# A change to a kernel

A Trainium2 kernel in raw Bass. Each change is traced through the code before it is run; then its result is given, and at the end why.

## The inputs

From the reference program:

~~~python
D_MODEL = 1024
BATCH = 1
SEQ = 256
DEPTH = 1
CHUNK = 64
M_HEADS = 4
M_HEAD_DIM = D_MODEL // M_HEADS
M_WIDTH = M_HEADS * M_HEAD_DIM
CONV_K = 4
SGU_BLOCK = 128
SGU_GROUPS = 4
SGU_WIDTH = D_MODEL
SGU_GROUP_DIM = SGU_WIDTH // SGU_GROUPS
D_FF = 2816
PROJ_SIZES = (M_WIDTH, M_WIDTH, M_WIDTH, M_WIDTH, M_HEADS, M_HEADS, 2 * SGU_WIDTH, D_MODEL, D_MODEL)
N_PROJ = 4 * M_WIDTH + 2 * M_HEADS + 2 * SGU_WIDTH + 2 * D_MODEL
RMS_EPS = 1e-6
LN_EPS = 1e-5
DEPTH_2 = 2
N_EVEN = (DEPTH_2 + 1) // 2
N_ODD = DEPTH_2 // 2
N_SUB = 3
FFN_RES = 0.5
D_FF_2 = ((8 * D_MODEL // 3 + 127) // 128) * 128
POOL_WINDOWS = (2, 4, 8, 16)
POOL_GROUPS = len(POOL_WINDOWS)
POOL_DIM = D_MODEL // 2
POOL_GROUP_DIM = POOL_DIM // POOL_GROUPS
D_SSM = D_MODEL
SSD_HEADDIM = 64
SSD_HEADS = D_SSM // SSD_HEADDIM
SSD_GROUPS = 2
D_STATE = 128
CONV_DIM = D_SSM + 2 * SSD_GROUPS * D_STATE
SSD_CHUNK = 128
IN_AB = POOL_DIM + D_SSM + CONV_DIM + SSD_HEADS
OUT_AB = POOL_DIM + D_SSM
def setup_inputs(seed=0):
    out = dict(first_inputs(seed))
    for name, value in second_inputs(seed + 1).items():
        if name != "x":
            out[name + "_2"] = value
    return out
def setup_inputs(seed=0):
    import zlib
    import numpy as np
    out = dict(_drawn_inputs(seed))
    spreads = {}
    factors = {'mlstm_conv_b': 8.0,
     'mlstm_b_igate': 8.0,
     'mlstm_head_norm_g': 4.352,
     'sgu_norm_g': 4.095,
     'sgu_norm_b': 8.0,
     'ffn2_norm_g': 3.075,
     'pool_scale_2': 7.122,
     'ssd_conv_b_2': 8.0,
     'ssd_d_2': 8.0,
     'ssd_norm_g_2': 4.354,
     'mla_q_norm_g_2': 8.0,
     'mla_kv_norm_g_2': 8.0}
    for name, (base, spread) in spreads.items():
        noise = np.random.default_rng([zlib.crc32(name.encode()), seed]).standard_normal(out[name].shape)
        drawn = base * np.exp(spread * noise) if base else spread * noise
        out[name] = __import__('jax').numpy.asarray(drawn.astype(out[name].dtype))
    for name, factor in factors.items():
        out[name] = (out[name] * factor).astype(out[name].dtype)
    return out
~~~

## The kernel

This version passes the check below. Parts that the changes do not touch are left out, as marked.

~~~python
import numpy as np
import concourse.bass as bass
from concourse import mybir
from contextlib import ExitStack
P = 128
T = 256
W = T + 2
D = 1024
KD = D // P
DFF = 2816
STEPS = DFF // 256
BLK = 2048
SLOTS = 3
# ... lines 14 to 16 left out
MLA_H, NOPE, ROPE = 16, 64, 32
DQ = NOPE + ROPE
NEG = -1.0e30
RMS_EPS, LN_EPS = 1e-6, 1e-5
FFN_BLOCKS = 3 * STEPS
MIX1_IN, MIX1_OUT = 32, 4
MIX2_IN, MIX2_OUT = 12, 6
MIX3_IN, MIX3_UQ, MIX3_UKV, MIX3_OUT = 4, 8, 2, 4
PHASES = [("ffn", 0, FFN_BLOCKS), ("mix1", 0, MIX1_IN + MIX1_OUT), ("ffn", 1, FFN_BLOCKS), ("final", 0, 0),
          ("ffn", 2, FFN_BLOCKS), ("mix2", 0, MIX2_IN + MIX2_OUT), ("ffn", 3, FFN_BLOCKS),
          ("ffn", 4, FFN_BLOCKS), ("mix3", 0, MIX3_IN + MIX3_UQ + MIX3_UKV + MIX3_OUT), ("ffn", 5, FFN_BLOCKS),
# ... lines 28 to 34 stand in the diff
PARAMS = [("g_ffn1", 8), ("g_mix", 8), ("g_ffn2", 8), ("g_final", 8), ("conv_w1", 64), ("conv_b1", 16),
          ("b_i", 1), ("b_f", 1), ("head_g", 8), ("sgu_bs", 128), ("mod_b", 144), ("norm_g2", 48),
          ("pool_scale", 4), ("conv_w2", 48), ("conv_b2", 12), ("dt_bias", 1), ("a_log", 1), ("ssd_d", 8),
          ("ssd_g", 8), ("q_g", 6), ("kv_g", 2), ("g_final2", 8), ("c", 8), ("w_if", 512), ("w_dt", 128),
          ("w_krope", 768), ("pool_w", 512), ("sgu_wT", 512)]
CONSTS = [("ident", 128), ("maskT", 128), ("ones", 128), ("rope_perm", 96), ("inv_freq", 1),
          ("pool_fix", 64), ("row_of3", 16)]
def offsets(table):
    at, o = {}, 0
    for name, width in table:
# ... lines 45 to 47 left out
def build_program(nc, a_x, a_pos, a_stream, a_mod, a_params, a_consts, a_sgu, a_out, phases=PHASES):
# ... lines 49 to 51 left out
    P_AT, P_N = offsets(PARAMS)
    C_AT, C_N = offsets(CONSTS)
    first_block, b0 = [], 0
    for _, _, nb in phases:
        first_block.append(b0)
        b0 += nb
    N_BLOCKS = b0
    N_GROUPS = sum(MOD_GROUPS[i] for kind, i, _ in phases if kind == "ffn")
    with ExitStack() as ctx:
# ... lines 61 to 63 left out
        def sem(name):
            if name not in sems:
                sems[name] = ctx.enter_context(nc.semaphore(name))
            return sems[name]
        raw = sb("raw", [P, SLOTS, BLK])
        whi = sb("whi", [P, SLOTS, BLK], F32R)
        wlo = sb("wlo", [P, SLOTS, BLK], F32R)
# ... lines 71 to 79 left out
        xm_wide = sb("xm", [P, KD, W])
        xm = xm_wide[:, :, 0:T]
# ... lines 82 to 84 left out
        xh = sb("xh", [P, KD, T], F32R)
        xl = sb("xl", [P, KD, T], F32R)
# ... lines 87 to 95 left out
        cols = sb("cols", [P, 72])
# ... lines 97 to 102 left out
        (_, _, y) = region(y_gap=([P, 16, T], F32), y_gap2=([P, 256], F32), y_tiles=([P, KD, T], F32))
        bank = [ctx.enter_context(nc.psum_tensor(f"bank{i}", [P, 512], F32)) for i in range(8)]
        ACC = bank[0:4]
        GATE, UP, STAT, MODP = bank[4:8]
        def pair(b):
            return b[:, :].rearrange("p (m t) -> p m t", m=2)
        def prm(name):
            lo, hi = P_AT[name]
            return params[:, lo:hi]
        def cst(name):
            lo, hi = C_AT[name]
            return consts[:, lo:hi]
        ident, ones = cst("ident"), cst("ones")
        def slot_of(n0):
            return n0 % SLOTS
        def use_of(n0, i=0, per=0):
            return n0 // SLOTS + (per // SLOTS) * i
        def act_split(act, n0, i=0, per=0):
# ... lines 121 to 124 left out
            if n0 >= SLOTS:
                act.wait_ge(sem("w_used"), n0 - SLOTS + 1 + per * i)
            act.activation(whi[:, s, :], raw[:, s, :], ACT.Copy).then_inc(sem("w_hi_ready"), 1)
        def dve_split(dve, n0, i=0, per=0):
# ... lines 129 to 132 left out
            dve.tensor_tensor(wlo[:, s, :], raw[:, s, :], whi[:, s, :].bitcast(F32), ALU.subtract)\
               .then_inc(sem("w_lo_ready"), 1)
# ... lines 135 to 146 left out
        def act_split_halves(act, n):
# ... lines 148 to 152 left out
            if b >= SLOTS:
                act.wait_ge(sem("w_used"), b - SLOTS + 1)
            act.activation(whi[:, s, 0:H], raw[:, s, 0:H], ACT.Copy).then_inc(sem("w_half_ready"), 1)
            act.activation(whi[:, s, H:BLK], raw[:, s, H:BLK], ACT.Copy).then_inc(sem("w_hi_ready"), 1)
        def dve_split_half(dve, n, half):
            if norm_block(n) is None:
                return
            b = norm_block(n)
            s = slot_of(b)
            if half == 0:
                dve.wait_ge(sem("w_half_ready"), halves_index[n] + 1)
                dve.tensor_tensor(wlo[:, s, 0:H], raw[:, s, 0:H], whi[:, s, 0:H].bitcast(F32), ALU.subtract)
                return
            c0, c1 = ((H, 3 * H // 2), (3 * H // 2, BLK))[half - 1]
            dve.wait_ge(sem("w_hi_ready"), b + 1)
            ins = dve.tensor_tensor(wlo[:, s, c0:c1], raw[:, s, c0:c1], whi[:, s, c0:c1].bitcast(F32), ALU.subtract)
            if half == 2:
                ins.then_inc(sem("w_lo_ready"), 1)
        PASSES = ((0, 0), (0, 1), (1, 0))
        def pe_in(pe, n0, out, i=0, per=0, first_pass_waits=None, beside=None):
            s = slot_of(n0)
            pe.wait_ge(sem("w_lo_ready"), n0 + 1 + per * i)
            if first_pass_waits is not None:
                for part in range(2):
                    for k in range(KD):
                        pe.wait_ge(sem(("xn_rounded", "xn_split")[part]), first_pass_waits + k + 1)
                        for m in range(2):
                            c = k * 256 + m * P
                            for w in ((whi, wlo) if part == 0 else (whi,)):
                                last = pe.matmul(out[:, m, :], w[:, s, c:c + P], (xh, xl)[part][:, k, :],
                                                 start=(part == 0 and k == 0 and m == 0 and w is whi),
                                                 stop=(part == 1 and k == KD - 1), skip_group_check=True)
                last.then_inc(sem("w_used"), 1)
                return
            for m in range(2):
                for k in range(KD):
                    for j, (wp, ap) in enumerate(PASSES):
                        last = pe.matmul(out[:, m, :], (whi, wlo)[wp][:, s, k * 256 + m * P:k * 256 + m * P + P],
                                         (xh, xl)[ap][:, k, :], start=(k == 0 and j == 0), stop=(k == KD - 1 and j == 2))
                    if beside is not None and k % 4 == 3 and (m, k) != (1, 7):
                        beside(2 * m + k // 4)
# ... lines 194 to 199 stand in the diff
            s = slot_of(n0)
            pe.wait_ge(sem("w_lo_ready"), n0 + 1)
            for tt in range(2):
                for k in range(KD):
                    for j, (wp, ap) in enumerate(PASSES):
                        last = pe.matmul(out[:, tt, :], (xh, xl)[ap][:, k, tt * P:tt * P + P],
                                         (whi, wlo)[wp][:, s, k * 256:k * 256 + 256],
                                         start=(k == 0 and j == 0), stop=(k == KD - 1 and j == 2))
            last.then_inc(sem("w_used"), 1)
        def pe_out(pe, n0, hi, lo, first, last_block, i=0, per=0, acc=ACC, banks_free=None, between=None, beside=None):
            s = slot_of(n0)
            pe.wait_ge(sem("w_lo_ready"), n0 + 1 + per * i)
            for d in range(KD):
                if d == 4 and between is not None:
                    between()
                if d == 4 and banks_free is not None:
                    pe.wait_ge(sem(banks_free[0]), banks_free[1])
                for kt in range(2):
                    for j, (wp, ap) in enumerate(PASSES):
                        c = kt * D + d * P
                        mm = pe.matmul(pair(acc[d // 2])[:, d % 2, :], (whi, wlo)[wp][:, s, c:c + P],
                                       (hi, lo)[ap][:, kt, :], start=(first and d % 2 == 0 and kt == 0 and j == 0),
                                       stop=(last_block and kt == 1 and j == 2), skip_group_check=True)
                if last_block and d + 1 in [hi for _, hi in X_TILES[:-1]]:
                    mm.then_inc(sem("acc_ready"), 1)
                if beside is not None and d in (1, 3, 5):
                    beside(d // 2)
            mm.then_inc(sem("w_used"), 1)
            if beside is not None:
                beside(3)
        def dve_residual(dve, n, r, last, scale=None, gain=None, acc=ACC):
            dve_split_half(dve, next_stage(n), 0)
            for b, (k0, k1) in enumerate(X_TILES):
                if b < X_STEPS - 1:
                    dve.wait_ge(sem("acc_ready"), (X_STEPS - 1) * r + b + 1)
                else:
                    dve.wait_ge(sem("w_used"), last + 1)
                if gain is None:
                    dve.scalar_tensor_tensor(out=x[:, k0:k1, :], in0=pair(acc[k0 // 2])[:, k0 % 2:k0 % 2 + k1 - k0, :],
                                             scalar=scale, in1=x[:, k0:k1, :], op0=ALU.mult, op1=ALU.add)\
                       .then_inc(sem("x_updated"), 1)
                else:
                    for k in range(k0, k1):
                        ins = dve.scalar_tensor_tensor(out=x[:, k, :], in0=pair(acc[k // 2])[:, k % 2, :],
                                                       scalar=gain[:, k:k + 1], in1=x[:, k, :], op0=ALU.mult, op1=ALU.add)
                    ins.then_inc(sem("x_updated"), 1)
                if next_stage(n) in FACTOR_LATER:
                    if b == 2:
                        dve_split_half(dve, next_stage(n), 1)
                elif next_stage(n) in pair_index and b in PAIRS_BEHIND:
                    for p in PAIRS_BEHIND[b]:
                        dve_pair(dve, next_stage(n), p)
        def next_stage(n):
            return n + 2 if phases[n + 1][0] == "final" and n + 2 < len(phases) else n + 1
# ... lines 254 to 265 stand in the diff
                    act.wait_ge(sem(f"x_loaded{k0 // 4}"), 16)
# ... lines 267 to 276 stand in the diff
            if n == AFTER_FINAL:
# ... lines 278 to 285 stand in the diff
            if split:
                for k in range(KD):
                    act.wait_ge(sem("xn_ready"), ready_before[n] + k + 1)
                    if shift is None:
                        ins = act.activation(xh[:, k, :], xm[:, k, :], ACT.Copy)
                    else:
                        ins = act.activation(xh[:, k, :], xm[:, k, :], ACT.Identity, bias=shift[:, k:k + 1])
                    ins.then_inc(sem("xn_rounded"), 1)
        def pe_keep_warm(pe, n, count):
# ... lines 295 to 309 stand in the diff
            pe.wait_ge(sem("sum_cols_ready"), 2)
            for b, (k0, k1) in enumerate(X_TILES):
                pe.wait_ge(sem("x_squared"), X_STEPS * ni + b + 1)
                for k in range(k0, k1):
                    for tt in range(2):
                        c = T + 2 * tt
                        mm = pe.matmul(STAT[:, c:c + 2], xm[:, k, tt * P:tt * P + P], sum_cols[:, k, :],
                                       start=(k == 0 and tt == 0), stop=(k == KD - 1), skip_group_check=True)
            mm.then_inc(sem("x_summed"), 1)
        def pe_norm(pe, n):
            ni = norm_index[n]
            if n == 0:
                pe.wait_ge(sem("eps_ready"), 4)
            else:
                pe.wait_ge(sem("silu_done"), STEPS * sum(kind == "ffn" for kind, _, _ in phases[:n]))
# ... lines 325 to 331 left out
            pe_keep_warm(pe, n, 24 if n == AFTER_FINAL else 10)
            pe.wait_ge(sem("rstd_ready"), ni + 1)
            for tt in range(2):
                c = tt + 2 if n == AFTER_FINAL else tt
                mm = pe.matmul(STAT[:, tt * P:tt * P + P], rstd[:, c:c + 1].to_broadcast([P, P]), ident,
                               start=(tt == 0), stop=True, skip_group_check=True)
            mm.then_inc(sem("rstd_spread"), 1)
            if n == AFTER_FINAL:
                for tt in range(2):
                    mm = pe.matmul(MODP[:, tt * P:tt * P + P], rstd[:, tt:tt + 1].to_broadcast([P, P]), ident,
                                   start=(tt == 0), stop=True, skip_group_check=True)
                mm.then_inc(sem("final_step"), 1)
            if phases[n][0] != "final":
                pe_keep_warm(pe, n, 18)
        def dve_norm(dve, n, g, shift=None, split=True):
            ni = norm_index[n]
            dve_split_half(dve, n, 1 if n else 0)
            if n == AFTER_FINAL:
                dve.wait_ge(sem("x_summed"), ni + 1)
                dve.tensor_scalar(std[:, 0:2], STAT[:, T:T + 4:2], RMS_EPS, None, ALU.add).then_inc(sem("final_step"), 1)
# ... lines 352 to 355 left out
            dve.wait_ge(sem("std_ready"), ni + 1)
# ... lines 357 to 361 left out
            if not split:
                for b, (k0, k1) in enumerate(X_TILES):
                    dve.wait_ge(sem("xn_rounded"), 8 * len(split_index) + b + 1)
                    dve.tensor_tensor(y[:, k0:k1, :], y[:, k0:k1, :], over(STAT[:, 0:T], [P, k1 - k0, T]), ALU.mult)\
                       .then_inc(sem("x_updated"), 1)
                return
            for k in range(KD):
                ins = dve.scalar_tensor_tensor(out=xm[:, k, :], in0=x[:, k, :], scalar=g[:, k:k + 1],
                                               in1=STAT[:, 0:T], op0=ALU.mult, op1=ALU.mult)
                ins.then_inc(sem("xn_ready"), 1)
            if phases[n][0] == "mix2":
                dve.tensor_copy(cols[64:80, 70:71], prm("dt_bias")[0:16, :])
            if phases[n][0] in ("mix2", "mix3"):
                dve.tensor_copy(xm_wide[:, :, T:W], shift.unsqueeze(2).to_broadcast([P, KD, 2])).then_inc(sem("shift_column"), 1)
            for k in range(KD):
                dve.wait_ge(sem("xn_rounded"), 8 * split_index[n] + k + 1)
                if shift is None:
                    ins = dve.tensor_tensor(xl[:, k, :], xm[:, k, :], xh[:, k, :].bitcast(F32), ALU.subtract)
                else:
                    ins = dve.scalar_tensor_tensor(out=xl[:, k, :], in0=xm[:, k, :], scalar=shift[:, k:k + 1],
                                                   in1=xh[:, k, :].bitcast(F32), op0=ALU.add, op1=ALU.subtract)
                ins.then_inc(sem("xn_split"), 1)
            if n in MOD_OF:
                layer, j = MOD_OF[n]
                dve.wait_ge(sem("x_updated"), X_STEPS * (last_stage(n) + 1))
# ... lines 387 to 390 left out
        def act_rounded_gain(act, n):
            g = prm(GAIN_OF[n])
            if n == 0:
                act.activation(std[:, 8:9], cols[:, 64:65], ACT.Sqrt)
                act.wait_ge(sem("gain_loaded"), 16)
                act.wait_ge(sem("x_loaded0"), 16)
                for k in range(4):
                    act.activation(xh[:, k, :], x[:, k, :], ACT.Identity, scale=g[:, k:k + 1]).then_inc(sem("xn_rounded"), 2)
                return
            for b, (k0, k1) in enumerate(X_TILES):
                act.wait_ge(sem("x_updated"), X_STEPS * (last_stage(n) + 1) - X_STEPS + b + 1)
                for k in range(k0, k1):
# ... lines 403 to 409 stand in the diff
        def dve_remainder(dve, n, k):
            g = prm(GAIN_OF[n])
            dve.scalar_tensor_tensor(out=xl[:, k, :], in0=x[:, k, :], scalar=g[:, k:k + 1],
                                     in1=xh[:, k, :].bitcast(F32), op0=ALU.mult, op1=ALU.subtract).then_inc(sem("xn_split"), 1)
        def dve_first_remainders(dve):
            g = prm(GAIN_OF[0])
            dve.wait_ge(sem("gain_loaded"), 16)
            for k in range(2):
                dve.wait_ge(sem("xn_rounded"), 2 * k + 2)
                dve_remainder(dve, 0, k)
            dve.wait_ge(sem("x_loaded1"), 16)
            for k in range(4, 8):
                dve.tensor_scalar(xh[:, k, :], x[:, k, :], g[:, k:k + 1], None, ALU.mult).then_inc(sem("xn_ready"), 1)
                if k < 6:
                    dve.wait_ge(sem("xn_rounded"), 2 * k - 2)
# ... lines 425 to 428 left out
        def dve_remainders(dve, n):
            for k in range(KD):
                dve.wait_ge(sem("xn_rounded"), 8 * split_index[n] + k + 1)
# ... lines 432 to 434 left out
        def dve_fold_squares(dve, n):
            i = N_PAIRS * pair_index[n]
            dve.wait_ge(sem("x_squared"), X_STEPS * norm_index[n] + X_STEPS)
            for step, w in enumerate((4, 2, 1)):
                if step:
                    dve.wait_ge(sem("x_paired"), i + step)
                dve.tensor_tensor(xm[:, 0:w, :], xm[:, 0:w, :], xm[:, w:2 * w, :], ALU.add)\
                   .then_inc(sem("x_paired"), 1 if step < 2 else N_PAIRS - 2)
        def pe_mean_squares(pe, n):
            if n == 0:
                pe.wait_ge(sem("consts_loaded"), 16)
            pe.wait_ge(sem("x_paired"), N_PAIRS * pair_index[n] + N_PAIRS)
            pe.matmul(STAT[:, 0:T], ones, xm[:, 0, :], start=True, stop=True, skip_group_check=True).then_inc(sem("x_summed"), 1)
# ... lines 448 to 454 left out
        def dve_factor(dve, n):
            dve.wait_ge(sem("std_ready"), norm_index[n] + 1)
            dve.reciprocal(rstd[:, :], std[:, :]).then_inc(sem("rstd_ready"), 1)
        def dve_final_inside(dve):
            g = prm("g_final")
            dve.wait_ge(sem("final_step"), 3)
            for k in range(KD):
                ins = dve.scalar_tensor_tensor(out=x[:, k, :], in0=x[:, k, :], scalar=g[:, k:k + 1], in1=MODP[:, 0:T],
                                               op0=ALU.mult, op1=ALU.mult)
                if k + 1 in [k1 for _, k1 in X_TILES]:
                    ins.then_inc(sem("x_updated"), 1)
        AFTER_FINAL = 4
        norm_index = {n: n - (n > 3) for n in range(len(phases)) if n != 3}
        pair_index = {n: i for i, n in enumerate(n for n in norm_index if n != AFTER_FINAL)}
        spread_index = {n: i for i, n in enumerate(n for n in norm_index if n not in FACTOR_LATER)}
        later_index = {n: i for i, n in enumerate(FACTOR_LATER)}
        split_index = {}
        for n, (kind, idx, _) in enumerate(phases):
# ... lines 473 to 483 left out
        GAIN_OF = {0: "g_ffn1", 1: "g_mix", 2: "g_ffn2", 3: "g_final", 10: "g_final2"}
        def dve_gain(dve, n):
            if n in MOD_OF:
                layer, j = MOD_OF[n]
                g = prm("norm_g2")[:, (3 * layer + j // 3) * KD:(3 * layer + j // 3 + 1) * KD]
                ins = dve.scalar_tensor_tensor(out=gmod[:, :], in0=mod_col(layer, j + 1), scalar=1.0, in1=g,
                                               op0=ALU.add, op1=ALU.mult)
                if n == AFTER_FINAL:
                    dve.memset(sum_cols[:, :, 0:1], 1.0).then_inc(sem("sum_cols_ready"), 1)
                    dve.tensor_tensor(sum_cols[:, :, 1], prm("g_final"), prm("g_final"), ALU.mult).then_inc(sem("sum_cols_ready"), 1)
                    ins.then_inc(sem("gmod_ready"), 1)
                    dve.wait_ge(sem("gmod_ready"), 1)
                    ins = dve.tensor_tensor(gmod[:, :], gmod[:, :], prm("g_final"), ALU.mult)
                ins.then_inc(sem("gmod_ready"), 1)
        def dve_phase_norm(dve, n):
# ... lines 499 to 502 left out
            else:
                dve_norm(dve, n, prm(GAIN_OF[n]), None, split=(n != 10))
        def dve_phase_residual(dve, n):
            last = first_block[n] + phases[n][2] - 1
            acc = ACC if phases[n][0] == "ffn" else MIX_ACC
            if n in MOD_OF:
                dve.wait_ge(sem("gres_ready"), 1 + sum(m < n for m in MOD_OF))
                dve_residual(dve, n, residual_index[n], last, gain=gres, acc=acc)
            else:
                dve_residual(dve, n, residual_index[n], last, acc=acc, scale=0.5 if n != 1 else 1.0)
        def pe_ffn(pe, n, f, groups):
            F0, S0 = first_block[n], STEPS * f
            pe_norm(pe, n)
# ... lines 516 to 523 stand in the diff
                pe_in(pe, b, pair(GATE), i, 6)
                if apart:
                    pe_apart(pe, STAT[:, 0:P])
                pe.wait_ge(sem("hid_ready"), S0 + 1 + q + 2 * i)
                pe_in(pe, b + 1, pair(UP), i, 6)
                pe.wait_ge(sem("hid_split"), S0 + 1 + q + 2 * i)
                return b + 2
            def turn(i, first):
                for q in range(2):
                    b = step(q, i, first and q == 0)
# ... lines 534 to 539 left out
        def pe_start_warm(pe, count):
            for _ in range(count):
                pe.matmul(GATE[:, 0:P], row_parts[:, 0:P], row_parts[:, 0:P], start=True, stop=True)
        def pe_first_block(pe, out):
            s = slot_of(0)
            for part, (w, xs) in enumerate(((whi, xh), (whi, xl), (wlo, xh))):
                if part == 2:
                    pe.wait_ge(sem("w_lo_ready"), 1)
                for k in range(KD):
                    if part == 0 and k == 0:
                        pe.wait_ge(sem("w_half_ready"), 1)
                    if part == 0 and k == 4:
                        pe_start_warm(pe, 12)
                        pe.wait_ge(sem("w_hi_ready"), 1)
                    if part == 0:
                        pe.wait_ge(sem("xn_rounded" if k < 4 else "xn_ready"), 2 * k + 2 if k < 4 else k - 3)
                    if part == 1:
                        pe.wait_ge(sem("xn_split"), k + 1)
                    for m in range(2):
                        c = k * 256 + m * P
                        mm = pe.matmul(out[:, m, :], w[:, s, c:c + P], xs[:, k, :], start=(part == 0 and k == 0 and m == 0),
                                       stop=(part == 2 and k == KD - 1), skip_group_check=True)
            mm.then_inc(sem("w_used"), 1)
        def pe_ffn_later(pe, n, f, groups):
# ... lines 564 to 567 left out
            else:
                pe_in(pe, F0, pair(ACC[0]), first_pass_waits=8 * split_index[n])
            pe_in(pe, F0 + 1, pair(ACC[1]))
            pe_mean_squares(pe, n)
            def turn(i, first):
                for q in range(2):
# ... lines 574 to 577 left out
                    if first and q == 0:
                        pe.wait_ge(sem("std_ready"), norm_index[n] + 1)
# ... lines 580 to 594 left out
        def pe_mod_fold(pe, n, f, groups):
            pe.wait_ge(sem("mod_summed"), group0[f] + groups)
            pe.wait_ge(sem("fold_ready"), 1)
            if n == AFTER_FINAL:
                pe.wait_ge(sem("x_updated"), X_STEPS * n)
# ... lines 600 to 604 left out
        def act_ffn_later(act, n, f):
# ... lines 606 to 608 left out
            if n == 0:
                act.wait_ge(sem("w_loaded_part"), 16)
                act.activation(whi[:, 0, 0:H], raw[:, 0, 0:H], ACT.Copy).then_inc(sem("w_half_ready"), 1)
                act.wait_ge(sem("w_loaded0"), 16)
                act.activation(whi[:, 0, H:BLK], raw[:, 0, H:BLK], ACT.Copy).then_inc(sem("w_hi_ready"), 1)
# ... lines 614 to 633 left out
            if n == 0:
                act.wait_ge(sem("params_loaded"), 16)
                act.activation(c_act[:, :], prm("c"), ACT.Silu).then_inc(sem("c_ready"), 1)
# ... lines 637 to 649 left out
        def dve_ffn_later(dve, n, f, groups):
# ... lines 651 to 666 left out
            def scale_gate(s, src, block, i=0, per=0, ps=0):
                dve.wait_ge(sem("w_used"), block + 1 + per * i)
# ... lines 669 to 671 left out
            def post(s, src, block, parity, i=0, per=0, ps=0, between=None):
                dve.wait_ge(sem("w_used"), block + 1 + per * i)
# ... lines 674 to 684 left out
            dve.wait_ge(sem("rstd_ready"), norm_index[n] + 1)
# ... lines 686 to 690 left out
            def mod_block(q, g0, i):
                s = q % 2
                dve.wait_ge(sem(f"mod_loaded{s}"), 16 * (2 * g0 + q // 2 + 1) + 32 * i)
                for t in range(2):
                    k = 2 * q + t
                    if k == 0:
                        ins = dve.tensor_scalar(mod_acc[:, :], mod_raw[:, s, 0:D], c_act[:, 0:1], None, ALU.mult)
                    else:
                        dve.wait_ge(sem("mod_step"), 8 * g0 + k + 8 * i)
                        ins = dve.scalar_tensor_tensor(out=mod_acc[:, :], in0=mod_raw[:, s, t * D:t * D + D],
                                                       scalar=c_act[:, k:k + 1], in1=mod_acc[:, :],
                                                       op0=ALU.mult, op1=ALU.add)
                    ins.then_inc(sem("mod_step"), 1)
# ... lines 704 to 738 left out
        def act_ffn(act, n, f, groups):
# ... lines 740 to 743 left out
            if n == 0:
                act_split(act, 1)
                act.wait_ge(sem("params_loaded"), 16)
                act.activation(c_act[:, :], prm("c"), ACT.Silu).then_inc(sem("c_ready"), 1)
            act_split(act, F0 + 2)
            def silu(gate_block, i=0, per=0):
                act.wait_ge(sem("w_used"), gate_block + 1 + per * i)
                act.activation(gate[:, :, :], pair(GATE), ACT.Silu).then_inc(sem("silu_done"), 1)
# ... lines 752 to 774 left out
        def dve_ffn(dve, n, f, groups):
# ... lines 776 to 787 left out
            def post(up_block, s, parity, i=0, per=0, ps=0):
                dve.wait_ge(sem("silu_done"), s + 1 + ps * i)
                dve.wait_ge(sem("w_used"), up_block + 1 + per * i)
                if s > 0:
                    dve.wait_ge(sem("hid_split"), s + ps * i)
                dve.tensor_tensor(hid[:, :, :], gate[:, :, :], pair(UP), ALU.mult).then_inc(sem("hid_ready"), 1)
# ... lines 794 to 796 left out
            def mod_block(q, g0, i):
                s = q % 2
                dve.wait_ge(sem(f"mod_loaded{s}"), 16 * (2 * g0 + q // 2 + 1) + 32 * i)
                for t in range(2):
                    k = 2 * q + t
                    if k == 0:
                        ins = dve.tensor_scalar(mod_acc[:, :], mod_raw[:, s, 0:D], c_act[:, 0:1], None, ALU.mult)
                    else:
                        dve.wait_ge(sem("mod_step"), 8 * g0 + k + 8 * i)
                        ins = dve.scalar_tensor_tensor(out=mod_acc[:, :], in0=mod_raw[:, s, t * D:t * D + D],
                                                       scalar=c_act[:, k:k + 1], in1=mod_acc[:, :],
                                                       op0=ALU.mult, op1=ALU.add)
                    ins.then_inc(sem("mod_step"), 1)
# ... lines 810 to 877 left out
        def dve_row_parts(dve, name, src, n, width=T, into=row_parts, done=0):
            step = sem(name)
            for i, p0 in enumerate((0, 32, 64)):
                part, rest = into[p0:p0 + n, 0:width], src if i == 0 else std[p0:p0 + n, 0:width]
                dve.tensor_copy(part, rest).then_inc(step, 1)
                if i < 2:
                    dve.wait_ge(step, done + 2 * i + 1)
                    dve.tensor_tensor(std[p0 + 32:p0 + 32 + n, 0:width], rest, part, ALU.subtract).then_inc(step, 1)
                    dve.wait_ge(step, done + 2 * i + 2)
        def pe_row(pe, out, h, c0, c1, start, parts=row_parts):
            return pe.matmul(out, row_of3[:, h:h + 1].to_broadcast([96, P]), parts[:, c0:c1], start=start, stop=True,
                             skip_group_check=True)
# ... lines 890 to 897 left out
        _, merged_hi, _, merged_lo = region(
# ... lines 899 to 903 left out
        def pe_mix1(pe, n, _):
# ... lines 905 to 925 left out
            def head_a(h):
# ... lines 927 to 930 left out
                for st in range(2):
                    for k in range(2):
                        mm = pe.matmul(ACC[0][:, 256 * st:256 * st + T - P * st], qk[:, 8 + 2 * h + k, st * P:st * P + P],
                                       qk[:, 2 * h + k, st * P:T], start=(st == 0 and k == 0), stop=(k == 1),
                                       skip_group_check=True)
# ... lines 936 to 944 left out
            def head_b(h):
# ... lines 946 to 954 left out
                for e in range(2):
                    c = h * DH_M + e * P
                    pe.matmul(ACC[2][:, e * T:e * T + T], v_tok[:, 0, c:c + P], p[:, 0:T], start=(e == 0), stop=False,
                              skip_group_check=True)
# ... lines 959 to 1001 left out
            for j in range(MIX1_IN):
                blk(j, **({"first_pass_waits": 8 * split_index[n]} if j == 0 else {}))
# ... lines 1004 to 1025 left out
        def act_mix1(act, n, _):
# ... lines 1027 to 1030 left out
            def row_chain():
                act.wait_ge(sem("rows_ready"), 1)
                act.wait_ge(sem("m1_masked"), 1)
                for row, p0, bias in ((0, 0, prm("b_i")), (1, 32, prm("b_f"))):
                    act.activation(r[0:4, row, 0:P], MODP[p0:p0 + 4, 0:P], ACT.Identity, bias=bias[p0:p0 + 4, :])
                    act.activation(r[0:4, row, P:T], MODP[64 + p0:68 + p0, P:T], ACT.Identity,
                                   bias=cols[64 + p0:68 + p0, 70:71]).then_inc(sem("m1_row"), 1)
# ... lines 1038 to 1040 left out
                act.activation(r[0:4, 2, :], r[0:4, 2, :], ACT.Exp, scale=-1.0).then_inc(sem("m1_row"), 1)
# ... lines 1042 to 1066 left out
                    act.wait_ge(sem("w_used"), F0 + j + 1)
# ... lines 1068 to 1076 left out
                act.wait_ge(sem("w_used"), F0 + j + 1)
# ... lines 1078 to 1310 left out
        def pe_mix2(pe, n, _):
# ... lines 1312 to 1353 left out
            def turn_x():
                pe.wait_ge(sem("m2_silu"), 4)
                for q in range(4):
                    tt, half = q // 2, q % 2
# ... lines 1358 to 1360 left out
            def cb_products():
                pe.wait_ge(sem("m2_silu"), 6)
                for g in range(2):
                    pe.wait_ge(sem("m2_x_tok"), g + 1)
                    pe.matmul(ACC[g][:, 0:T], xbc[:, 8 + g, 0:P], xbc[:, 10 + g, :], start=True, stop=True,
                              skip_group_check=True)
                    pe.matmul(ACC[g][:, 256:384], xbc[:, 8 + g, P:T], xbc[:, 10 + g, P:T], start=False, stop=True,
                              skip_group_check=True).then_inc(sem("m2_cb"), 1)
# ... lines 1369 to 1413 left out
            for b in range(MIX2_OUT):
                if b < 2:
# ... lines 1416 to 1418 left out
                    hi, lo = cat_hi[:, 2 * b:2 * b + 2, :], cat_lo[:, 2 * b:2 * b + 2, :]
                else:
                    pe.wait_ge(sem("m2_split"), b - 1)
                    hi, lo = xh[:, 2 * b - 4:2 * b - 2, :], xl[:, 2 * b - 4:2 * b - 2, :]
# ... lines 1423 to 1427 left out
        def act_mix2(act, n, _):
# ... lines 1429 to 1431 left out
            def row_chain():
                act.wait_ge(sem("rows_ready"), 2)
                for p0 in (0, 64):
                    ins = act.activation(cols[p0:p0 + 16, 67:68], MODP[64:80, T:T + 1], ACT.Identity, bias=cols[64:80, 70:71])
# ... lines 1436 to 1450 left out
                    act.wait_ge(sem("w_used"), F0 + j + 1)
# ... lines 1452 to 1460 left out
                act.wait_ge(sem("w_used"), F0 + j + 1)
# ... lines 1462 to 1476 left out
            for j in range(MIX2_IN):
                if 1 <= j < 10:
                    act_split(act, F0 + j + 2)
                if j >= 10:
                    if j == 11:
                        for g in range(4):
                            act.wait_ge(sem("m2_pooled"), g // 2 + 1)
                            act.activation(cat_hi[:, g, :], pair(POOLED[g // 2])[:, g % 2, :], ACT.Identity,
                                           scale=prm("pool_scale")[:, g:g + 1]).then_inc(sem("m2_cat_hi"), 1)
# ... lines 1486 to 1536 left out
        def dve_pooling(dve, g0):
# ... lines 1538 to 1557 left out
            for g in (g0, g0 + 1):
                s = xm[:, 4 * ((g + 1) % 2) + g, :]
                ins = dve.scalar_tensor_tensor(out=xm[:, g, :], in0=s, scalar=1.0 / (2 << g), in1=pu[:, g, :],
                                               op0=ALU.mult, op1=ALU.subtract)
                ins.then_inc(sem("m2_pool_d") if g == 3 else done, 1)
        def dve_mix2(dve, n, _):
# ... lines 1564 to 1644 left out
            def normalise(g):
# ... lines 1646 to 1648 left out
                for k in range(4 * g, 4 * g + 4):
                    ins = dve.scalar_tensor_tensor(out=xm[:, k, :], in0=xm[:, k, :], scalar=prm("ssd_g")[:, k:k + 1],
# ... lines 1651 to 1690 left out
        (_, pos_i, pos_f, turns_t, ang) = region(tab_gap=([P, 16, T], F32), tab_pos=([P, T], I32),
                                                 tab_pos_f=([P, T], F32), tab_turns=([P, T], F32), tab_angle=([P, 2, T], F32))
        SCALE = float(DQ) ** -0.5
# ... lines 1694 to 1707 left out
        def act_split_q(act, b):
            s = slot_of(b)
            act.wait_ge(sem(f"w_loaded{s}"), 16 * use_of(b) + 16)
            act.wait_ge(sem("w_used"), b - SLOTS + 1)
            for i in range(2):
                ins = act.activation(q_parts(whi, b)[i], q_parts(raw, b)[i], ACT.Copy)
            ins.then_inc(sem("w_hi_ready"), 1)
        def dve_split_q(dve, b):
            dve.wait_ge(sem("w_hi_ready"), b + 1)
            for i in range(2):
                ins = dve.tensor_tensor(q_parts(wlo, b)[i], q_parts(raw, b)[i], q_parts(whi, b)[i].bitcast(F32), ALU.subtract)
            ins.then_inc(sem("w_lo_ready"), 1)
# ... lines 1720 to 1764 left out
        def pe_mix3(pe, n, _):
# ... lines 1766 to 1789 left out
                pe.wait_ge(sem("w_lo_ready"), b + 1)
# ... lines 1791 to 1800 left out
                mm.then_inc(sem("w_used"), 1)
            def uv():
                b = F0 + UKV0 + 1
                s = slot_of(b)
                pe.wait_ge(sem("w_lo_ready"), b + 1)
                pe.wait_ge(sem("m3_evac"), MIX3_IN)
                for q in range(4):
                    tt, half = q // 2, q % 2
# ... lines 1809 to 1820 left out
                mm.then_inc(sem("w_used"), 1)
# ... lines 1822 to 1828 left out
                        pe.wait_ge(sem("w_lo_ready"), b + 1 + (i > 0))
                    elif r == 0:
                        pe.wait_ge(sem("w_lo_ready"), b + 2)
# ... lines 1832 to 1940 left out
                act.wait_ge(sem("w_used"), F0 + j + 1)
# ... lines 1942 to 1963 left out
            act.wait_ge(sem("w_used"), F0 + UKV0 + 1)
# ... lines 1965 to 1996 left out
                    act.wait_ge(sem("w_used"), F0 + UQ0 + 2 * g + max(r, 1))
# ... lines 1998 to 2087 left out
            dve.wait_ge(sem("w_used"), F0 + UKV0 + 2)
# ... lines 2089 to 2143 left out
        PE = {"ffn": lambda pe, n, f: (pe_ffn_later if n in FACTOR_LATER else pe_ffn)(pe, n, f, MOD_GROUPS[f]), "final": lambda pe, n, f: n in norm_index and pe_norm(pe, n),
              "mix1": pe_mix1, "mix2": pe_mix2, "mix3": pe_mix3}
# ... lines 2146 to 2148 left out
        DVE = {"ffn": lambda e, n, f: (dve_ffn_later if n in FACTOR_LATER else dve_ffn)(e, n, f, MOD_GROUPS[f]), "final": lambda e, n, f: n in norm_index and dve_phase_norm(e, n),
               "mix1": dve_mix1, "mix2": dve_mix2, "mix3": dve_mix3}
# ... lines 2151 to 2164 left out
                sp.wait_ge(sem("w_lo_ready"), s - SLOTS + 1 + SLOTS * turn)
# ... lines 2166 to 2177 left out
                sp.wait_ge(sem("x_updated"), X_STEPS * (len(phases) - 1) + b + 1)
# ... lines 2179 to 2299 left out
    half = ROPE // 2
# ... lines 2301 to 2333 left out
~~~

## The check

Each version is built for the chip and then run in the instruction-level simulator with its race detector on. The run must end, and the outputs must be finite and agree with the reference within bounds. A version can fail by a data race, a semaphore race, a deadlock, NaN or inf, wrong values, a read of memory that it has not written, or a refusal by the build. The simulator fills memory that was never written with NaN and refuses most reads of bytes that still belong to an earlier tile. The race detector takes semaphore waits and drains, with what follows from them, as order. Queue order serves between TensorE's matmuls and transposes, except in the row-tile case below; on another engine it does not order a compute instruction's write after an earlier compute instruction's read, whatever the distance. It also counts as data races, when nothing orders them, two engines on one PSUM bank and 32-partition quadrant, reads included; two matmuls from different row tiles of one tiling mode into one bank and quadrant; and two Pool instructions in which different Q7 cores both read or both write the same 16 partitions, the cores being counted from each operand's start partition. A wait on an engine's compute instruction covers its earlier compute instructions. Most reads of SBUF or PSUM bytes last written under another tensor's name are refused, padding included.

## Change 1, to the kernel above

~~~diff
--- before.py
+++ after.py
@@ -28,7 +28,7 @@
           ("final", 1, 0)]
 TABLES_AT = 7
 FACTOR_LATER = (0, 2)
-X_TILES = ((0, 2), (2, 4), (4, 6), (6, 8))
+X_TILES = ((0, 2), (2, 4), (4, 6), (6, 7), (7, 8))
 X_STEPS = len(X_TILES)
 MOD_GROUPS = {0: 3, 1: 3, 2: 4, 3: 4, 4: 4, 5: 0}
 GAIN_AFTER_STORE = (7,)
@@ -194,6 +194,24 @@
             last.then_inc(sem("w_used"), 1)
             if beside is not None:
                 beside(3)
+        def pe_two_blocks(pe, n, outs):
+            F0 = first_block[n]
+            for part in range(2):
+                for j, out in enumerate(outs):
+                    s = slot_of(F0 + j)
+                    if part == 0:
+                        pe.wait_ge(sem("w_lo_ready"), F0 + j + 1)
+                    for k in range(KD):
+                        if j == 0:
+                            pe.wait_ge(sem(("xn_rounded", "xn_split")[part]), 8 * split_index[n] + k + 1)
+                        for m in range(2):
+                            c = k * 256 + m * P
+                            for w in ((whi, wlo) if part == 0 else (whi,)):
+                                last = pe.matmul(out[:, m, :], w[:, s, c:c + P], (xh, xl)[part][:, k, :],
+                                                 start=(part == 0 and k == 0 and m == 0 and w is whi),
+                                                 stop=(part == 1 and k == KD - 1), skip_group_check=True)
+                    if part == 1:
+                        last.then_inc(sem("w_used"), 1)
         def pe_apart(pe, out):
             pe.matmul(out, ident_b[:, :], ident_b[:, :], start=True, stop=True, skip_group_check=True)
         def pe_tok(pe, n0, out):
@@ -254,12 +272,16 @@
         def last_stage(n):
             return n - 2 if phases[n - 1][0] == "final" else n - 1
         N_PAIRS = sum(k1 - k0 == 2 for k0, k1 in X_TILES)
-        PAIRS_BEHIND = {1: (0,), 2: (1,), 3: (2, 3)}
+        PAIRS_BEHIND = {1: (0,), 2: (1,), 4: (2,)}
         def dve_pair(dve, n, p):
             dve.wait_ge(sem("x_squared"), X_STEPS * norm_index[n] + p + 1)
             dve.tensor_tensor(xm[:, 2 * p, :], xm[:, 2 * p, :], xm[:, 2 * p + 1, :], ALU.add).then_inc(sem("x_paired"), 1)
         def act_norm(act, n, split=True, shift=None):
             ni = norm_index[n]
+            def gained(n, k0, k1):
+                for k in range(k0, k1):
+                    ins = act.activation(y[:, k, :], x[:, k, :], ACT.Identity, scale=prm(GAIN_OF[n])[:, k:k + 1])
+                ins.then_inc(sem("xn_rounded"), 1)
             act.activation(std[:, 8:9], cols[:, 64:65], ACT.Sqrt)
             for b, (k0, k1) in enumerate(X_TILES):
                 if n == 0:
@@ -267,10 +289,8 @@
                 else:
                     act.wait_ge(sem("x_updated"), X_STEPS * (last_stage(n) + 1) - X_STEPS + b + 1)
                 act.activation(xm[:, k0:k1, :], x[:, k0:k1, :], ACT.Square, scale=D ** -0.5).then_inc(sem("x_squared"), 1)
-                if not split:
-                    for k in range(k0, k1):
-                        ins = act.activation(y[:, k, :], x[:, k, :], ACT.Identity, scale=prm(GAIN_OF[n])[:, k:k + 1])
-                    ins.then_inc(sem("xn_rounded"), 1)
+                if not split and b < 2:
+                    gained(n, k0, k1)
             if n == 0:
                 act.wait_ge(sem("w_loaded_part"), 16)
                 act.activation(whi[:, 0, 0:H], raw[:, 0, 0:H], ACT.Copy).then_inc(sem("w_half_ready"), 1)
@@ -278,8 +298,13 @@
                 act.wait_ge(sem("final_step"), 2)
                 act.activation(std[:, 0:4], std[:, 0:4], ACT.Sqrt).then_inc(sem("std_ready"), 1)
             else:
+                if not split:
+                    gained(n, 4, 6)
                 act.wait_ge(sem("x_summed"), ni + 1)
                 act.activation(std[:, 0:2], STAT[:, T:T + 2], ACT.Sqrt, bias=cols[:, 64:65]).then_inc(sem("std_ready"), 1)
+                if not split:
+                    gained(n, 6, 7)
+                    gained(n, 7, 8)
             if n == 0:
                 act.wait_ge(sem("w_loaded0"), 16)
                 act.activation(whi[:, 0, H:BLK], raw[:, 0, H:BLK], ACT.Copy).then_inc(sem("w_hi_ready"), 1)
@@ -295,15 +320,16 @@
             bank_ = GATE if n == 0 or phases[n - 1][0] in ("ffn", "final") else ACC[0]
             for _ in range(count):
                 pe.matmul(bank_[:, 0:P], ident_b[:, :], ident_b[:, :], start=True, stop=True, skip_group_check=True)
-        WARM_AHEAD = {1: 8, 2: 4, 3: 6}
         def pe_sums(pe, n):
-            for t in range(N_PAIRS):
-                if t in WARM_AHEAD and n > 0:
-                    pe_keep_warm(pe, n, WARM_AHEAD[t])
-                pe.wait_ge(sem("x_paired"), N_PAIRS * pair_index[n] + t + 1)
+            ni = norm_index[n]
+            for t, k in ((0, 0), (1, 2), (None, 6), (None, 7), (2, 4)):
+                if t is None:
+                    pe.wait_ge(sem("x_squared"), X_STEPS * ni + k - 2)
+                else:
+                    pe.wait_ge(sem("x_paired"), N_PAIRS * pair_index[n] + t + 1)
                 for tt in range(2):
-                    mm = pe.matmul(STAT[:, T + tt:T + tt + 1], xm[:, 2 * t, tt * P:tt * P + P], cols[:, 68:69],
-                                   start=(t == 0 and tt == 0), stop=(t == N_PAIRS - 1), skip_group_check=True)
+                    mm = pe.matmul(STAT[:, T + tt:T + tt + 1], xm[:, k, tt * P:tt * P + P], cols[:, 68:69],
+                                   start=(t == 0 and tt == 0), stop=(t == 2), skip_group_check=True)
             mm.then_inc(sem("x_summed"), 1)
         def pe_both_sums(pe, n):
             ni = norm_index[n]
@@ -403,7 +429,7 @@
                     act.activation(xh[:, k, :], x[:, k, :], ACT.Identity, scale=g[:, k:k + 1]).then_inc(sem("xn_rounded"), 1)
         def act_squares(act, half):
             act.activation(xm[:, 4 * half:4 * half + 4, :], x[:, 4 * half:4 * half + 4, :], ACT.Square, scale=D ** -0.5)\
-               .then_inc(sem("x_squared"), X_STEPS // 2)
+               .then_inc(sem("x_squared"), 2 + half)
         def act_root(act, n):
             act.wait_ge(sem("x_summed"), norm_index[n] + 1)
             act.activation(std[:, :], STAT[:, 0:T], ACT.Sqrt, bias=cols[:, 64:65]).then_inc(sem("std_ready"), 1)
@@ -516,8 +542,7 @@
             if S0:
                 pe.wait_ge(sem("silu_done"), S0)
                 pe.wait_ge(sem("hid_ready"), S0)
-            pe_in(pe, F0, pair(GATE), first_pass_waits=8 * split_index[n])
-            pe_in(pe, F0 + 1, pair(UP))
+            pe_two_blocks(pe, n, (pair(GATE), pair(UP)))
             def step(q, i, apart):
                 b = F0 + 2 + 3 * q
                 pe.wait_ge(sem("silu_done"), S0 + 1 + q + 2 * i)
~~~

### Trace

1. Hunks in order.
 - `X_TILES` goes from four tiles to five, splitting (6,8) into (6,7) and (7,8). `X_STEPS` becomes 5, which touches `acc_ready`, `x_updated`, `x_squared`, and the banks `acc[0..3]`.
 - New `pe_two_blocks`: banks GATE and UP, slots of F0 and F0+1, semaphores `w_lo_ready`, `xn_rounded`, `xn_split`, `w_used`.
 - `PAIRS_BEHIND` becomes {1:(0,), 2:(1,), 4:(2,)}; `N_PAIRS` becomes 3.
 - `act_norm`: the `y` gain copies move into `gained`, called in the loop for b<2 and later for (4,6), (6,7), (7,8).
 - `pe_sums`: five terms, with planes 6 and 7 taken unpaired; `WARM_AHEAD` goes.
 - `act_squares`: increments of 2 and 3.
 - `pe_ffn`: two `pe_in` calls become one `pe_two_blocks`.

2. `acc_ready` counts. `pe_out` increments where `d + 1 in [hi for _, hi in X_TILES[:-1]]`, now d+1 in {2,4,6,7}, so four per residual. `dve_residual` waits `(X_STEPS - 1) * r + b + 1` for b=0..3, that is 4r+1 to 4r+4. The last tile, b=4, waits `w_used` at `last + 1`. The counts agree, so no hang comes from here.

3. What does each wait protect, in banks? `pe_out` writes `pair(acc[d // 2])[:, d % 2, :]`. Values of d 0,1 go to acc[0]; 2,3 to acc[1]; 4,5 to acc[2]; 6,7 to acc[3]. A bank is [P,512] fp32, one 2 KiB bank, and the pair view puts d=6 in columns 0..255 and d=7 in columns 256..511 of that same bank. Under the old tiles each increment came after both halves of a bank were written.
 - Tile b=0: DVE reads acc[0] after d=1, while PE is on d=2 and later, in acc[1]. Clear.
 - Tile b=2: DVE reads acc[2] after d=5, while PE goes to acc[3]. Clear.
 - Tile b=3, (6,7): the wait is met by the increment on the last matmul of d=6. DVE then reads `pair(acc[3])[:, 0:1, :]`.
 PE does not stop after d=6. Its next instructions are the d=7 products, kt=0,1 times three passes, six matmuls into acc[3] columns 256..511 over all 128 partitions.

4. Does anything hold PE back at d=7, or DVE until d=7 ends? In the printed `pe_out`, the `banks_free` and `between` hooks act at d==4 only, and `beside` runs after d=1, 3, 5 and at the end. No wait stands between d=6 and d=7. On DVE the `w_used` wait covering d=7 is taken only for b=4, after the b=3 read has been issued. The DVE work before b=3 is the b=2 tile and perhaps a half split or pair, none of which waits on d=7.
 So a TensorE write and a VectorE read meet on bank acc[3], in all four quadrants, with no order between them. Disjoint columns do not help: the Trainium skill's PSUM page says any two engines on one bank and quadrant collide, whichever bytes they touch, and asks for guarding by bank × quadrant. This is a data race by the check.

5. Is it limited to one phase? The gain branch reads `pair(acc[k // 2])[:, k % 2, :]` with k=6 for b=3, the same bank. Every ffn residual passes ACC through `dve_residual`, from n=0 on. `MIX_ACC` is defined in lines left out, but the ffn phases suffice.

6. Does something fail earlier, within phase 0? `act_squares` gives 2+3=5 on `x_squared`, and `dve_fold_squares` waits X_STEPS\*0+5=5. Its `x_paired` increments are 1, 1, and N_PAIRS-2=1, total 3; `pe_mean_squares` waits 3. That closes.

7. `dve_pair` and `pe_sums`, for n=1: ni=1, pair_index=1. Pairs 0, 1, 2 are issued behind b=1, 2, 4, and wait `x_squared` 5+1, 5+2, 5+3. PE waits `x_paired` 4, 5, then `x_squared` 5+4 and 5+5, then `x_paired` 6. `act_norm` gives one `x_squared` per tile, after `x_updated` 1..5. Planes 0, 2, 6, 7, 4 are summed; planes 6 and 7 hold raw squares and 0, 2, 4 hold pair sums, so all eight are covered. The start is the first matmul only, the rest add or overwrite by cleared bits in STAT columns 256 and 257. Correct.

8. AFTER_FINAL: `pe_both_sums` waits 5\*ni+b+1 for five tiles, and its planes 0..7 are all covered. `dve_final_inside` increments at k+1 in {2,4,6,7,8}, five, matching X_STEPS per phase. `pair_index` leaves n=4 out, so no pair increments are missing.

9. `gained` at n=10: increments come in order b=0, 1, then (4,6), (6,7), (7,8). DVE waits `8 * len(split_index) + b + 1` for b=0..4, after the rstd steps. ACT's `x_summed` wait stands before the last two; PE's sums depend on squares issued earlier and on `x_paired`, not on `xn_rounded`, so no cycle. The names that `gained` uses resolve inside `act_norm`.

10. `pe_two_blocks`: part 0, j=0 waits `w_lo_ready` F0+1 and `xn_rounded` k+1; j=1 waits F0+2, with xh already complete. Part 1, j=0 waits `xn_split`; each j then gives `w_used`, GATE first. The increment's position leaves both slots held until then; the third slot serves F0+2, whose split waits `w_used` F0. GATE and UP each get one start, in separate banks, and the `silu_done` and `hid_ready` waits stand ahead. Where DVE issues the split of F0+1 is in lines left out; it cannot depend on PE's part 1 by any printed line.

11. Weighing. Counts and sums carry over to five tiles. The fault is the split of one PSUM bank across two release points: DVE reads acc[3] for plane 6 while PE writes plane 7 into it. It is met at the first residual, n=0, and recurs in the ffn phases, on any schedule the printed waits permit. The forecast is a data race from a PSUM bank conflict.

Verdict before the run: it fails with a data race (chance of passing: 5 in 100).

### Result

The version failed with a data race.

~~~text
PsumBankConflict: PSUM bank conflict (core 0): DVE READ(bank3) and the earlier PE WRITE(bank3) both use PSUM bank 3, partitions 0-31, and nothing orders them: the earlier instruction is PE instruction #1702 and engine DVE is only synchronized with PE instructions through #1696.
Prior Instruction I-1116 :  PE Matmult out=[dt.float32@bank3_set+256:[[512, 128], [1, 256]]] in=[dt.float32r@hid_hi_set+256:[[1024, 128], [1, 256]], dt.float32r@wlo_set+6016:[[6144, 128], [1, 128]]] start_tensor_calc=False stop_tensor_calc=True tile_size=(128, 128) tile_position=(0, 0)  update:S[w_used]++1
Current Instruction I-11495 : DVE TensorScalarPtr wait:S[acc_ready]>=4 out=[dt.float32@x_set+1536:[[2048, 128], [1, 256]]] in=[dt.float32@bank3_set:[[512, 128], [1, 256]], 0.5, dt.float32@x_set+1536:[[2048, 128], [1, 256]]] op0=AluOpType.mult reverse0=False op1=AluOpType.add reverse1=False apply_transpose=False is_tensor_scalar_addr=False is_scalar_tensor_tensor=True is_tensor_tensor_scan=False negate_second_output=False  update:S[x_updated]++1
~~~

## Trying a fix

Steps 3 and 4 found it: the DVE read of bank3 released by `acc_ready` >= 4 is tile (6, 7), ordered only through PE #1696, while PE #1702, the last d=7 product, carries `w_used`. Both bank3 tiles need that `w_used` wait; five tiles can stay.

~~~diff
--- before.py
+++ after.py
@@ -249,5 +249,5 @@
             dve_split_half(dve, next_stage(n), 0)
             for b, (k0, k1) in enumerate(X_TILES):
-                if b < X_STEPS - 1:
+                if b < X_STEPS - 2:
                     dve.wait_ge(sem("acc_ready"), (X_STEPS - 1) * r + b + 1)
                 else:
~~~

Tiles 3 and 4 now both wait for `w_used` at `last + 1`, after the final matmul into the shared bank. The first three waits keep 4r+1 to 4r+3; the fourth increment follows them in PE order and is counted by the next residual. PE never waits for tile 3 inside `pe_out`, so no cycle arises. The remaining risk is a fault hidden behind the first, in `pe_two_blocks` or a left-out line that assumes four tiles. Chance of passing: 83 in 100.

The patched version passed the check.

The patched version was not run on a chip; in the check no further fault showed. After the last residual no printed wait counts the fourth `acc_ready` increment, which is safe because it follows the counted increments in PE order. The patch cures the fault with one changed wait. It gives up the overlap of tile (6, 7) with the d=7 products, but keeps five tiles with separate `x_updated` increments. The `acc_ready` increment after d=6 no longer releases its own tile. It stays in the count, and dropping it would mean renumbering the waits.

## Why change 1 failed

The rule is that a reader must be ordered against every TensorE write to the same bank and 32-partition quadrant: the release comes after the write, or the write waits for the reader. The check and the Trainium skill's PSUM page both count by bank and quadrant. Before the change each release followed both halves of a bank.

On hardware the fault can show where the two accesses overlap in time: they raise `PSUM_COLLISION`, disjoint columns included, and colliding reads mostly return wrong data. Not run on a chip.

The trace in hindsight. The forecast was right, and steps 3 and 4 decided it. Step 2's counts, four increments against four waits, were sound and rightly closed only the hang. Step 5 left `MIX_ACC` open as unprinted, and step 10 left the split of F0+1 to unprinted lines. The failing run stops before settling those; the patched version keeps `pe_two_blocks` and the new sums, so its pass fits the closings in steps 6 to 10. The trace named no second fault, and none showed.

To carry over. When a tile table that drives both release points and readers is made finer, check every release that now falls inside one PSUM bank: unless the TensorE writes still to come touch other quadrants or wait for the reader, a reader let go after the first half meets them, whatever the columns.
